# A change to a kernel

A Trainium2 kernel in Tile. Each change is traced through the code before it is run; then its result is given, and at the end why.

## The inputs

From the reference program:

~~~python
D_MODEL = 1024
BATCH = 1
SEQ = 128
DEPTH = 2
DEC_BATCH = 1
DEC_SEQ = 256
PAST_LEN = 128
GRID_W = 64
N_MIXERS = 2
N_S5_LAYERS = (DEPTH + 1) // 2
N_LRU_LAYERS = DEPTH // 2
S5_GROUP = 16
S5_GROUPS = D_MODEL // S5_GROUP
S5_STATE = 64
LRU_WIDTH = D_MODEL
LRU_BLOCKS = 16
LRU_BLOCK = LRU_WIDTH // LRU_BLOCKS
LRU_C = 8.0
CONV_W = 4
CONV_LEFT = 2
D_FF = 2816
ALPHA = (2.0 * DEPTH) ** 0.25
BETA = (8.0 * DEPTH) ** -0.25
LN_EPS = 1e-5
F32 = jnp.float32
kernel_name = "hybrid_s5_rglru_macaron_diffusion_step"
~~~

The reference program's inputs, by name, type and shape:

~~~text
x_prompt: float32 [1, 128, 1024]
x_sample: float32 [1, 256, 1024]
c: float32 [1, 1024]
state_s5: float32 [1, 1, 2, 2, 64, 64]
state_lru: float32 [1, 1, 2, 1024]
c_ctx: float32 [1024]
ada_w: float32 [2, 1024, 9216]
ada_b: float32 [2, 9216]
ln_g: float32 [2, 3, 1024]
ln_b: float32 [2, 3, 1024]
ffn_w_up: float32 [2, 2, 1024, 5632]
ffn_w_down: float32 [2, 2, 2816, 1024]
s5_w_in: float32 [1, 1024, 1024]
s5_a_re: float32 [1, 2, 64, 64]
s5_a_im: float32 [1, 2, 64, 64]
s5_log_dt: float32 [1, 2, 64]
s5_b_re: float32 [1, 64, 64, 16]
s5_b_im: float32 [1, 64, 64, 16]
s5_c_re: float32 [1, 64, 16, 64]
s5_c_im: float32 [1, 64, 16, 64]
s5_d: float32 [1, 1024]
s5_w_glu: float32 [1, 1024, 2048]
lru_w_in: float32 [1, 1024, 2048]
lru_conv_w: float32 [1, 4, 1024]
lru_conv_b: float32 [1, 1024]
lru_w_a: float32 [1, 2, 16, 64, 64]
lru_b_a: float32 [1, 2, 1024]
lru_w_x: float32 [1, 2, 16, 64, 64]
lru_b_x: float32 [1, 2, 1024]
lru_lambda: float32 [1, 2, 1024]
lru_w_out: float32 [1, 1024, 1024]
~~~

## The kernel

This version passes the check below. Parts that the changes do not touch are left out, as marked.

~~~python
from contextlib import ExitStack
import numpy as np
import concourse.bass as bass
from concourse import mybir
F32 = mybir.dt.float32
F32R = mybir.dt.float32r
I32 = mybir.dt.int32
ET = mybir.EngineType
AF = mybir.ActivationFunctionType
OP = mybir.AluOpType
PSUM = bass.MemoryType.PSUM
DRAM = bass.MemoryType.DRAM
D = 1024
NP, NS = 128, 256
N = NP + NS
KT = 8
FT = 22
ALPHA = 4.0 ** 0.25
EPS = 1e-5
Q = 8
NC_ = 49
ADA_BUFS = 3
ADA_VEC = [(0, 2, 2)] + [(1, s, kind) for s in range(3) for kind in range(3) if s < 2 or kind == 2]
# ... lines 24 to 29 stand in the diff
    ps, n = t.ap[0]
    n = n if np_ is None else np_
    return bass.AP(t.tensor, t.offset + p0 * ps + off, [[ps, n]] + [list(d) for d in dims])
def backbone(ctx, tc, a, o):
    nc = tc.nc
    V, S, G, PE = nc.vector, nc.scalar, nc.gpsimd, nc.tensor
    def pool(name, bufs=1, **k):
        return ctx.enter_context(tc.tile_pool(name=name, bufs=bufs, **k))
    def phase(st, name, side="left"):
        return st.enter_context(tc.tile_pool(name=name, bufs=1, side=side, reuse_waits="tile"))
    const = pool("const")
    rawp = pool("raw", 7)
    hip = pool("hi", 5)
    lop = pool("lo", 5)
    adp = pool("ada")
    evp = pool("ev", 2)
    act = pool("act")
    scr = pool("scr", 2)
    sml = pool("sml", 2)
    dram = pool("dram", space=DRAM)
    mmp = pool("mm", 6, space=PSUM)
    aux = pool("aux", 2, space=PSUM)
    def psum():
        return mmp.tile([128, 512], F32, name="mm", tag="mm")
    def psaux():
        return aux.tile([128, 512], F32, name="aux", tag="aux")
# ... lines 56 to 62 stand in the diff
            mod[l, s] = const.tile([128, 3, KT, 2], F32, name=f"mod{l}{s}")
    def ada_chunks():
        for l in range(2):
            for s in range(3):
                groups = [[(0, tp), (1, tp)] for tp in range(4)] if (l, s) == (0, 0) else \
                    [[(kind, tp) for tp in range(4)] for kind in (0, 1)]
                for group in groups + [[(2, tp) for tp in range(4)]]:
                    if (l, s, group[0][0]) in ADA_VEC:
                        vec_todo.extend((l, s, group[0][0], t) for t in range(KT))
                        continue
                    for j in range(len(group)):
                        for kh in range(2):
                            yield l, s, group, j, kh
    vec_todo = []
    ada_todo = list(ada_chunks())
    ada_loaded = []
# ... lines 79 to 83 left out
    def ada_room(pool, bufs):
        assert not any(x[2] for x in ada_loaded)
        ada_extra[:] = pool, bufs, 0
    def ada_load(cap=99, q=nc.gpsimd):
        while ada_todo and len(ada_loaded) < min(cap, ADA_BUFS + ada_extra[1]):
            extra = ada_extra[2] < ada_extra[1]
            pool = ada_extra[0] if extra else adp
            w = pool.tile([128, 4, 256], F32, name="adaw", tag="adaw", bufs=ada_extra[1] if extra else ADA_BUFS)
            ada_extra[2] += extra
            c = ada_todo.pop(0)
            l, s, group, j, kh = c
            kind, tp = group[j]
            q.dma_start(w, a["ada_w"][l, s, kind * 4 + tp, kh])
            ada_loaded.append((c, w, extra))
    def ada_fill(n=1, load=True, bank=psaux, flush=True):
        for _ in range(n):
            if not ada_loaded:
                return
            (l, s, group, j, kh), w, extra = ada_loaded.pop(0)
            ada_extra[2] -= extra
            if kh == 0:
                if flush:
                    ada_flush(bank)
                ada_acc[0] = bank()
            acc = ada_acc[0]
            for q in range(4):
                PE.matmul(acc[32 * q:32 * q + 32, :256], cond[:, kh * 4 + q, 6 - 2 * j:38 - 2 * j], w[:, q, :],
                          start=kh == 0, stop=kh == 1, tile_position=(0, 32 * q))
            if load:
                ada_load()
            if kh == 1:
                if j == 0:
                    ada_acc[1] = evp.tile([128, 256], F32, name="adae", tag="adae")
                    S.activation(ada_acc[1], acc[:, :256], AF.Copy)
# ... lines 118 to 121 left out
    def vec_pool():
        st = ExitStack()
        vec[3] = vp = phase(st, "vec")
        vec[:2] = vp.tile([128, 2, D], F32, name="cb"), vp.tile([128, 256], mybir.dt.bfloat16, name="dump")
        nc.sync.dma_start(vec[0], bass.AP(a["condr"].tensor, 0, [[0, 128], [1, 2 * D]]))
        S.activation(vec[0], vec[0], AF.Silu)
        return st
    def ada_vec():
        if not vec_todo:
            return
        l, s, kind, t = vec_todo.pop(0)
# ... lines 133 to 159 left out
    def ada_need(l, s, kinds=(0, 1, 2), tps=range(4)):
        while True:
# ... lines 162 to 166 left out
            elif any((l, s, *x) in need for p in ada_pend for x in p[2] if p[:2] == (l, s)) or not ada_loaded:
                ada_flush()
            else:
                ada_fill(load=ada_extra[0] is None)
                if ada_extra[0] is not None:
                    ada_load(len(ada_loaded) + len(ada_todo) - 64, q=nc.sync)
    def load_const(name):
        t = const.tile(list(a[name].shape), F32, name="c_" + name)
        nc.sync.dma_start(t, a[name])
        return t
    fst = ExitStack()
    ada_room(phase(fst, "ada0"), 6)
# ... lines 179 to 185 stand in the diff
            nc.sync.dma_start(r[:, k, :], a["x"][k])
    load_x(0, 1)
    posr = load_const("posr")
    zero = const.tile([1, 32], F32R, name="zero")
    G.memset(zero.bitcast(F32), 0.0)
    omean = const.tile([128, 1], F32, name="omean")
    G.memset(omean, 1.0 / D)
    hh = act.tile([128, KT, 392], F32R, name="hh")
    hl = act.tile([128, KT, 392], F32R, name="hl")
    lag = const.tile([128, 6, KT], F32, name="lag")
    lab = const.tile([128, 6, KT], F32, name="lab")
    def fetched(src, n):
        raw = rawp.tile([128, 1024], F32, name="raw", tag="raw")
        nc.sync.dma_start(raw[:, :n], src)
        return raw
    def split_raw(raw, n, E=S):
        hi = hip.tile([128, 1024], F32R, name="hi", tag="hi")
        lo = lop.tile([128, 1024], F32R, name="lo", tag="lo")
        if E is S:
            S.activation(hi[:, :n], raw[:, :n], AF.Copy)
        else:
            E.tensor_copy(hi[:, :n], raw[:, :n])
        V.tensor_tensor(lo[:, :n], raw[:, :n], hi[:, :n], op=OP.subtract)
        return hi, lo
    def stream(src, n):
        return split_raw(fetched(src, n), n)
# ... lines 212 to 216 left out
    def load_pairs(srcs):
        return [[stream(src[:, kh * 1024:kh * 1024 + 1024], 1024) for src in srcs] for kh in range(2)]
    def pairs(w, n, xh, xl, at={}):
        ps = [(psum(), psum()) for _ in w[0]]
        for k in range(KT):
            if k in at:
                at[k]()
            for i, t in enumerate(w[k // 4]):
                for ag in range(2):
                    mm3(ps[i][ag][:, :n], t, k % 4 * 256 + ag * 128, xh[:, k, :n], xl[:, k, :n], k == 0, k == KT - 1)
        return ps
    def load_singles(srcs):
        return [stream(src, 1024) for src in srcs]
    def singles(w, n, xh, xl, at={}):
        ps = [psum() for _ in w]
        for k in range(KT):
            if k in at:
                at[k]()
# ... lines 235 to 237 left out
    def params(i, t0=0, t1=KT, out=None):
        m = mod[divmod(i, 3)]
        if out is None:
            out = (sml.tile([128, KT, 2], F32, name="gs", tag="gs"), sml.tile([128, KT, 2], F32, name="bs", tag="bs"))
        gs, bs = out[0][:, t0:t1], out[1][:, t0:t1]
        V.tensor_scalar(gs, m[:, 1, t0:t1], 1.0, None, op0=OP.add)
        if i > 0:
            bc = lambda t: vw(t, (i - 1) * KT + t0, [[1, t1 - t0], [0, 2]])
            V.tensor_tensor(bs, gs, bc(ln_b), op=OP.mult)
            V.tensor_tensor(bs, bs, m[:, 0, t0:t1], op=OP.add)
            V.tensor_tensor(gs, gs, bc(ln_g), op=OP.mult)
# ... lines 249 to 251 left out
    def split_act(src, k, n):
        S.activation(hh[:, k, :n], src, AF.Copy)
        V.tensor_tensor(hl[:, k, :n], src, hh[:, k, :n], op=OP.subtract)
    def modulate(k, gs, bs):
        h = wtile()
        for c0, c1, g in COLS:
            S.activation(h[:, c0:c1], r[:, k, c0:c1], AF.Identity, bias=bs[:, k, g:g + 1], scale=gs[:, k, g:g + 1])
        split_act(h, k, N)
    class Norm:
        def __init__(self, i):
# ... lines 262 to 266 left out
            if i < 5:
                ada_need(*divmod(i + 1, 3), kinds=(0, 1))
                self.gs, self.bs = params(i + 1)
                pp = phase(self.st, f"pre{i}", side="right")
                self.ph = pp.tile([128, KT, NX], F32R, name="ph")
                self.pl = pp.tile([128, KT, NX], F32R, name="pl")
                for j, t in enumerate((self.gs, self.bs)):
                    hi, lo = (x[:, :, N + 2 * j:N + 2 * j + 2] for x in (self.ph, self.pl))
                    S.activation(hi, t, AF.Copy)
                    V.tensor_tensor(lo, t, hi, op=OP.subtract)
        def add(self, m):
            s1, s2 = self.sums
            if m == 0:
                V.tensor_copy(s1, r[:, 0, :])
                S.activation(s2, r[:, 0, :], AF.Square)
            else:
                sq = wtile()
                S.activation(sq, r[:, m, :], AF.Square)
                if self.i == 5 and m == KT - 1:
                    self.last = [(r[:, m, :], sq)]
                    return
                V.tensor_tensor(s1, s1, r[:, m, :], op=OP.add)
                V.tensor_tensor(s2, s2, sq, op=OP.add)
# ... lines 290 to 296 stand in the diff
            w = [load(srcs[j:j + n]) for j in range(0, len(srcs), n)]
            ps = group(w[0], NX, self.ph, self.pl, {4: self.stats})
            for j, x in enumerate(w[1:]):
                ps = ps + group(x, NX, self.ph, self.pl, {} if j else {2: self.spread})
            nxt = load(then)
            self.rest()
            return ps, nxt
        def stats(self):
            st = psaux()
            terms = [self.sums, *self.last]
            PE.matmul(st[:, 0:6], vw(zero, 0, [[0, 128]]), zero[:, 0:6], start=True, stop=False)
            for e, t in enumerate(terms):
# ... lines 309 to 312 left out
            t = lambda n, w=3: sml.tile([128, w], F32, name=n, tag=n)
            mv, t3, nv, yn = t("mv", 6), t("t3"), t("nv"), t("yn", 6)
            y3, nm = yn[:, 0:3], yn[:, 3:6]
            E = V if self.i == 5 else G
            S.activation(mv, st[:, 0:6], AF.Copy)
            E.tensor_tensor(t3, mv[:, 0:3], mv[:, 0:3], op=OP.mult)
            E.tensor_tensor(t3, mv[:, 3:6], t3, op=OP.subtract)
            E.tensor_scalar(t3, t3, 0.0, EPS, op0=OP.max, op1=OP.add)
            E.tensor_scalar(nv, t3, -0.5, None, op0=OP.mult)
            E.tensor_scalar(y3.bitcast(I32), t3.bitcast(I32), -0.5, float(0x5F3759DF), op0=OP.mult, op1=OP.add)
            for _ in range(3):
                E.tensor_tensor(t3, y3, y3, op=OP.mult)
                E.tensor_tensor(t3, t3, nv, op=OP.mult)
                E.tensor_scalar(t3, t3, 1.5, None, op0=OP.add)
                E.tensor_tensor(y3, t3, y3, op=OP.mult)
            E.tensor_scalar(nm, mv[:, 0:3], -1.0, None, op0=OP.mult)
            E.tensor_tensor(nm, nm, y3, op=OP.mult)
            hi, lo = (sml.tile([128, 6], F32R, name=n, tag=n) for n in ("sthi", "stlo"))
            E.tensor_copy(hi, yn)
            E.tensor_tensor(lo, yn, hi, op=OP.subtract)
            self.stat = hi, lo
        def spread(self):
            self.rs = scr.tile([128, N], F32, name="rs", tag="rs", bufs=1)
            self.ms = scr.tile([128, N], F32, name="ms", tag="ms", bufs=1)
            for j, dst in enumerate((self.rs, self.ms)):
# ... lines 338 to 342 left out
                S.activation(dst, ps[:, :N], AF.Copy)
        def rest(self):
            i = self.i
            for k in range(KT):
                V.tensor_tensor(r[:, k, :], r[:, k, :], self.rs, op=OP.mult)
                V.tensor_tensor(r[:, k, :], r[:, k, :], self.ms, op=OP.add)
                modulate(k, self.gs, self.bs)
                G.tensor_scalar(r[:, k, :], r[:, k, :], lag[:, i, k:k + 1], lab[:, i, k:k + 1],
                                op0=OP.mult, op1=OP.add)
        def final(self):
            i = self.i
            on = {k: G if k in (2, 5) else V for k in range(KT)}
            scale = lambda k: on[k].tensor_tensor(r[:, k, :], r[:, k, :], self.rs, op=OP.mult)
            with tc.manual_schedule(engines={ET.DVE, ET.Activation, ET.Pool}):
                scale(0)
                scale(2)
                scale(1)
                for k in (0, 1, 3, 2, 4, 6, 5, 7):
                    if k > 2:
                        scale(k)
                    on[k].tensor_tensor(r[:, k, :], r[:, k, :], self.ms, op=OP.add)
                    S.activation(r[:, k, :], r[:, k, :], AF.Identity, bias=ln_b[:, i, k:k + 1],
                                 scale=ln_g[:, i, k:k + 1])
                    nc.sync.dma_start(o["y"][k], r[:, k, :])
        def apply(self, ps):
            gw = sml.tile([128, 4], F32, name="gw", tag="gw", bufs=4)
# ... lines 369 to 371 left out
            for c0, c1, g in COLS:
                V.scalar_tensor_tensor(t[:, c0:c1], self.ms[:, c0:c1], gw[:, g:g + 1], t[:, c0:c1],
# ... lines 374 to 377 left out
    def ffn(i, splits, prev, side, before_last=None, first=None):
# ... lines 379 to 381 left out
        gate = sml.tile([128, KT, 2], F32, name="gate", tag="gate")
        nf0 = sum(splits[:1])
        zs = []
        def finish(z):
            zh = zp.tile([128, N], F32R, name="zh", tag="zh", bufs=max(splits))
            zl = zp.tile([128, N], F32R, name="zl", tag="zl", bufs=max(splits))
            S.activation(zh, z, AF.Copy)
            V.tensor_tensor(zl, z, zh, op=OP.subtract)
            zs.append((zh, zl))
        def evac(pa, pg):
            sl = scr.tile([128, N], F32, name="sl", tag="sl")
            z = wtile()
            S.activation(sl, pg[:, :N], AF.Silu)
            V.tensor_tensor(z, sl, pa[:, :N], op=OP.mult)
            finish(z)
        def evac_pre(pa, pg):
# ... lines 398 to 400 left out
            for c0, c1, g in COLS:
                S.activation(sl[:, c0:c1], tg[:, c0:c1], AF.Silu, bias=bg[g])
            for c0, c1, g in COLS:
                V.scalar_tensor_tensor(ta[:, c0:c1], ta[:, c0:c1], ba[g], sl[:, c0:c1], op0=OP.add, op1=OP.mult)
            finish(ta)
        with ExitStack() as st:
            f0 = 0
            up = lambda f: a["up"][l, s, f]
            for si, nf in enumerate(splits):
                zs.clear()
                f = f0
                if si == 0:
                    if prev is None:
                        f = 3
                        pss = first(lambda kh: [stream(up(j)[:, kh * 1024:kh * 1024 + 1024], 1024) for j in range(f)])
                        zp = phase(st, f"z{i}")
                        for ps in pss:
                            evac(*ps)
                    else:
                        zp = phase(st, f"z{i}")
                        f = 2
                        pss, w = prev.pre(load_pairs, pairs, [up(j) for j in range(f)], 1, [up(f)])
                        for ps in pss:
                            evac_pre(*ps)
                        prev.close()
# ... lines 426 to 432 stand in the diff
                    G.tensor_scalar(gate, mod[l, s3][:, 2], 0.5, None, op0=OP.mult)
                if si == last:
                    if before_last is not None:
                        before_last()
                    norm = Norm(i)
                for m in range(KT):
                    ps = psum()
                    ws = [stream(a["down"][l, s, m, :, (f0 + k0) * 128:(f0 + min(k0 + 8, nf)) * 128],
                                 (min(k0 + 8, nf) - k0) * 128) for k0 in range(0, nf, 8)]
                    for k in range(nf):
                        if k in (0, 3, 6):
                            side()
                        mm3(ps[:, :N], ws[k // 8], k % 8 * 128, zs[k][0], zs[k][1], k == 0, k == nf - 1)
                    for c0, c1, g in COLS:
                        V.scalar_tensor_tensor(r[:, m, c0:c1], ps[:, c0:c1], gate[:, m, g:g + 1], r[:, m, c0:c1],
                                               op0=OP.mult, op1=OP.add)
                    if si == last:
                        norm.add(m)
                f0 += nf
        return norm
# ... lines 453 to 461 left out
    def vexp(out, x, k, p):
        V.tensor_scalar(x, x, -87.0, 88.0, op0=OP.max, op1=OP.min)
        V.tensor_scalar(k, x, 1.4426950408889634, MAGIC, op0=OP.mult, op1=OP.add)
        V.tensor_scalar(k, k, MAGIC, None, op0=OP.subtract)
# ... lines 466 to 471 left out
        V.tensor_tensor(p, p, x, op=OP.mult)
        V.tensor_tensor(p, p, x, op=OP.mult)
        V.tensor_tensor(p, p, x, op=OP.add)
        V.tensor_scalar(p, p, 1.0, None, op0=OP.add)
        V.tensor_scalar(k, k, MAGIC + 127.0, None, op0=OP.add)
        V.tensor_scalar(k.bitcast(I32), k.bitcast(I32), 23, None, op0=OP.logical_shift_left)
        V.tensor_tensor(out, p, k, op=OP.mult)
    def s5_tables(gp_):
# ... lines 480 to 485 left out
        are, aim, ldt = par[:, 0:64], par[:, 64:128], par[:, 128:192]
        dt, mag, ang, kq, rr, z, sn, cs, t0, t1 = [gp_.tile([128, 64], F32, name=f"s5t{j}") for j in range(10)]
        vexp(dt, ldt, t0, t1)
        V.tensor_tensor(z, dt, are, op=OP.mult)
        vexp(mag, z, t0, t1)
        V.tensor_tensor(ang, dt, aim, op=OP.mult)
        yield
        V.tensor_scalar(t0, ang, 2.0 / np.pi, MAGIC, op0=OP.mult, op1=OP.add)
        V.tensor_scalar(kq, t0, MAGIC, None, op0=OP.subtract)
# ... lines 495 to 497 left out
        V.tensor_tensor(z, rr, rr, op=OP.mult)
        V.tensor_scalar(t0, z, -1.9515295891e-4, 8.3321608736e-3, op0=OP.mult, op1=OP.add)
        V.tensor_tensor(t0, t0, z, op=OP.mult)
        V.scalar_tensor_tensor(t0, t0, -1.6666654611e-1, z, op0=OP.add, op1=OP.mult)
        V.tensor_tensor(t0, t0, rr, op=OP.mult)
        V.tensor_tensor(sn, t0, rr, op=OP.add)
        V.tensor_scalar(t0, z, 2.443315711809948e-5, -1.388731625493765e-3, op0=OP.mult, op1=OP.add)
        V.tensor_tensor(t0, t0, z, op=OP.mult)
        V.scalar_tensor_tensor(t0, t0, 4.166664568298827e-2, z, op0=OP.add, op1=OP.mult)
        V.tensor_tensor(t0, t0, z, op=OP.mult)
        V.scalar_tensor_tensor(t0, z, -0.5, t0, op0=OP.mult, op1=OP.add)
        V.tensor_scalar(cs, t0, 1.0, None, op0=OP.add)
        V.tensor_scalar(t0, kq, 0.25, -0.375, op0=OP.mult, op1=OP.add)
        V.tensor_scalar(t0, t0, MAGIC, None, op0=OP.add)
        V.tensor_scalar(t0, t0, MAGIC, None, op0=OP.subtract)
        V.scalar_tensor_tensor(kq, t0, -4.0, kq, op0=OP.mult, op1=OP.add)
        V.tensor_scalar(t0, kq, 2.0, None, op0=OP.is_equal)
        V.tensor_scalar(t1, kq, 0.0, None, op0=OP.is_equal)
        V.tensor_tensor(t1, t1, t0, op=OP.subtract)
        V.tensor_scalar(t0, kq, 3.0, None, op0=OP.is_equal)
        V.tensor_scalar(ang, kq, 1.0, None, op0=OP.is_equal)
        V.tensor_tensor(ang, ang, t0, op=OP.subtract)
        V.tensor_tensor(rr, sn, t1, op=OP.mult)
        V.tensor_tensor(z, cs, ang, op=OP.mult)
        V.tensor_tensor(rr, rr, z, op=OP.add)
        V.tensor_tensor(z, cs, t1, op=OP.mult)
        V.tensor_tensor(t0, sn, ang, op=OP.mult)
        V.tensor_tensor(z, z, t0, op=OP.subtract)
        pw = gp_.tile([128, 2, 9, 64], F32, name="s5pw", tag="gch", bufs=2)
        G.memset(pw[:, 0, 0, :], 1.0)
        G.memset(pw[:, 1, 0, :], 0.0)
# ... lines 529 to 533 left out
        def cmul(outr, outi, ar, ai, br, bi, dims):
# ... lines 535 to 537 left out
            V.tensor_tensor(outr, p[0], p[1], op=OP.subtract)
# ... lines 539 to 541 left out
        for h in (1, 2, 4):
            P = lambda ri, e: vw(pw, ri * 576 + e * 64, [[64, h], [1, 64]])
            B = lambda ri: vw(pw, ri * 576 + h * 64, [[0, h], [1, 64]])
            cmul(P(0, h + 1), P(1, h + 1), P(0, 1), P(1, 1), B(0), B(1), [[64, h], [1, 64]])
        V.tensor_tensor(t0, are, are, op=OP.mult)
        V.tensor_tensor(t1, aim, aim, op=OP.mult)
        V.tensor_tensor(t0, t0, t1, op=OP.add)
# ... lines 549 to 551 left out
        V.tensor_tensor(t0, mag, are, op=OP.mult)
        V.tensor_tensor(t1, ang, aim, op=OP.mult)
        V.tensor_tensor(t0, t0, t1, op=OP.add)
        V.tensor_tensor(sn, t0, dt, op=OP.mult)
        V.tensor_tensor(t0, ang, are, op=OP.mult)
        V.tensor_tensor(t1, mag, aim, op=OP.mult)
        V.tensor_tensor(t0, t0, t1, op=OP.subtract)
        V.tensor_tensor(cs, t0, dt, op=OP.mult)
# ... lines 560 to 565 left out
        for ri in range(2):
# ... lines 567 to 570 left out
            G.memset(pg[0:64, ri, 9], 0.0)
            G.memset(pg[64:128, ri, 0], 0.0)
        yield
        def build_e(ch):
# ... lines 575 to 580 left out
            G.memset(bb[:, :, 64:80], 0.0)
# ... lines 582 to 584 left out
            cmul(ov(0), ov(1), qv(sn), qv(cs), bv(0), bv(1), [[16, 4], [1, 16]])
            E = gp_.tile([128, 4, 2, 128], F32, name="s5E", tag="ech")
            pv = lambda ri: vw(pe, ri * 512 + g0, [[1, 4], [64, 8], [0, 16]])
            bv = lambda ri: vw(bb, ri * 80, [[16, 4], [0, 8], [1, 16]])
            ov = lambda ri: vw(E, ri * 128, [[256, 4], [16, 8], [1, 16]])
            cmul(ov(0), ov(1), pv(0), pv(1), bv(0), bv(1), [[128, 4], [16, 8], [1, 16]])
            return bc, ncr, bb, E
        def build_g(ch, bc, ncr):
# ... lines 593 to 600 left out
            V.tensor_tensor(ov(0), p[0], p[1], op=OP.subtract)
            p = vw(tq, 0, [[160, 4], [16, 10], [1, 16]])
            G.tensor_tensor(ov(1), cv(ncr, 0), pv(1), op=OP.mult)
            G.tensor_tensor(p, cv(bc, 3), pv(0), op=OP.mult)
            G.tensor_tensor(ov(1), ov(1), p, op=OP.subtract)
            nc.gpsimd.dma_start(gd[ch].rearrange("p (b c) -> p b c", c=128), vw(Gt, 16, [[160, 8], [1, 128]]))
            return Gt
        def store_e(ch, E):
            eo = gp_.tile([128, 1024], F32, name="s5eo", tag="eo")
            for j in range(2):
                pt = psum()
                for b in range(4):
                    PE.transpose(pt[:, b * 128:b * 128 + 128], E[:, j * 2 + b // 2, b % 2, :], ident)
                S.activation(eo[:, j * 512:j * 512 + 512], pt, AF.Copy)
                yield
            nc.gpsimd.dma_start(etd[ch], eo)
        def taps(ch, bb, Gt):
            kx = (psum(), psum())
            for ri in range(2):
                for d in range(2):
                    for q in range(4):
                        PE.matmul(kx[d][32 * q:32 * q + 32, 0:128], bb[64 * d:64 * d + 64, ri, q * 16:q * 16 + 32],
                                  Gt[64 * d:64 * d + 64, q, ri, 32 * d:32 * d + 128],
                                  start=ri == 0, stop=ri == 1, tile_position=(64 * d, 32 * q))
            ks = gp_.tile([128, 240], F32, name="s5ks", tag="ks")
            S.activation(ks[:, 0:128], kx[1][:, 0:128], AF.Copy)
            S.activation(ks[:, 128:240], kx[0][:, 16:128], AF.Copy)
            V.tensor_tensor(ks[:, 112:128], ks[:, 112:128], kx[0][:, 0:16], op=OP.add)
            V.scalar_tensor_tensor(ks[:, 112:128], mask, dsk[:, ch:ch + 1], ks[:, 112:128], op0=OP.mult, op1=OP.add)
# ... lines 630 to 636 stand in the diff
            nxt = build_e(ch + 1) if ch < 15 else None
            yield
            taps(ch, cur[2], Gt)
            yield
            if nxt:
                Gt = build_g(ch + 1, *nxt[:2])
            cur = nxt
            yield
        for s in range(Q):
            nc.gpsimd.dma_start(td[16 * s:16 * s + 16],
                                kd.rearrange("(g j) c -> j g c", j=32)[0:16, :, (7 - s) * 16:(7 - s) * 16 + 128])
        yield
    gen = [None]
    def beside(slots, n, soon=0, nvec=0):
        c = [0, 0]
        n += nvec
        def side():
            c[0] += 1
            if gen[0] is None and c[0] > slots:
                return
            if c[1] < n and (c[0] * n >= (c[1] + 1) * slots or c[1] < soon and c[0] % 2 == 0):
                c[1] += 1
                (ada_vec if c[1] <= nvec else ada_fill)()
            elif gen[0] is not None:
                with tc.high_priority(offset=-120):
                    next(gen[0], None)
        return side
    est = ExitStack()
    early = []
    def s5(i, prev):
        l, s3 = divmod(i, 3)
        with ExitStack() as st:
            sa = phase(st, "s5a")
            Ut = sa.tile([128, 64 * NC_ + 16], F32, name="s5U")
            G.memset(Ut[:, 64 * NC_:], 0.0)
# ... lines 672 to 679 left out
            def proj(h, pre, before_last=None):
                if pre:
                    ps, nxt[0] = prev.pre(load_singles, singles, [sin(j) for j in range(4)], 2, [sin(4), sin(5)])
                else:
                    ps = singles(nxt[0], N, hh, hl) + singles(load_singles([sin(6), sin(7)]), N, hh, hl)
                for m in range(4 * h, 4 * h + 4):
                    j = m % 4
                    stg = stage()
                    G.memset(stg[:, :, 16:17], 0.0)
# ... lines 689 to 695 left out
                    if pre:
                        S.activation(stg[:, :, 17:49], ins, AF.Identity, bias=b[1])
                    else:
                        S.activation(stg[:, :, 17:49], ins, AF.Copy)
# ... lines 700 to 706 left out
            with ExitStack() as st2:
# ... lines 708 to 711 left out
                G.memset(sb[:, 0], 0.0)
                def on_act(o, i):
                    S.activation(o, i, AF.Copy)
                def inputs(b):
                    if b < 4:
                        et = early[b]
                    else:
                        et = rawp.tile([128, 1024], F32, name="raw", tag="raw")
# ... lines 720 to 727 left out
                    src = lambda c0, n, d: vw(px, c0, [[2 * CP, 4], [CP, 2], [1, n]], 64 * d, 64)
# ... lines 729 to 733 left out
                def steps(E, g0, n):
                    for k in range(32):
                        f0, ns = (k, 2) if k < 16 else (17 + k, 1)
                        av = lambda j: vw(a8, j * 128 + g0, [[0, ns], [64, 2], [1, n]])
                        sv = lambda o, d: vw(sb, f0 * 128 + g0 + o, [[17 * 128, ns], [d, 2], [1, n]])
                        new = wtile if E is V else (lambda: sp.tile([128, 4 * n], F32, name="s5p", tag="p", bufs=2))
                        p1, p2 = (vw(new(), 0, [[2 * n, ns], [n, 2], [1, n]]) for _ in range(2))
                        yield E.tensor_tensor(p1, av(0), sv(0, 64), op=OP.mult)
                        yield E.tensor_tensor(p2, av(1), sv(64, -64), op=OP.mult)
                        yield E.tensor_tensor(sv(128, 64), sv(128, 64), p1, op=OP.add)
                        yield E.tensor_tensor(sv(128, 64), sv(128, 64), p2, op=OP.add)
                al = {}
                def al_tiles():
                    for m in range(8):
                        p_, tag = ((hip, "hi"), (lop, "lo"))[m % 2]
                        al[m] = p_.tile([128, 1024], F32R, name="al", tag=tag).bitcast(F32)
                        G.memset(al[m][:, NC_ * 16:], 0.0)
                def align(copy, m, c0, n, s0, dr, d):
                    copy(vw(al[m], c0 * 16, [[16, n], [8, 2], [1, 8]], 64 * d, 64),
                         vw(sb, s0 * 128 + m * 8, [[128 * dr, n], [64, 2], [1, 8]], 64 * d, 64))
                def direct(m):
                    py = psum() if m < 6 else psaux()
                    tt = rawp.tile([128, 1024], F32, name="raw", tag="raw")
# ... lines 757 to 762 left out
                def outputs(m, py):
                    gt = [rawp.tile([128, 1024], F32, name="raw", tag="raw") for _ in range(2)]
                    for j in range(2):
                        nc.sync.dma_start(gt[j], gd[m * 2 + j])
                    for g in range(8):
                        for ri in range(2):
                            c0 = ((g % 4) * 2 + ri) * 128
                            PE.matmul(py[:, g * CP:g * CP + CP], gt[g // 4][:, c0:c0 + 128],
                                      vw(al[m], ri * 8 + g, [[16, CP]]), start=False, stop=g == 7 and ri == 1)
                    Y = sp.tile([128, 8, NC_], F32, name="s5Y", tag="Y", bufs=3)
                    S.activation(Y, vw(py, 0, [[CP, 8], [1, NC_]]), AF.Gelu_apprx_tanh)
# ... lines 774 to 778 left out
                with tc.manual_schedule(engines={ET.Pool}):
                    proj(1, False, al_tiles)
                    with tc.manual_schedule(engines={ET.DVE, ET.Activation, ET.SP}):
# ... lines 782 to 788 left out
                        def split(m, e):
                            if e == 0:
                                S.activation(hh[:, m, :392], yc[m], AF.Copy)
                            else:
                                V.tensor_tensor(hl[:, m, :392], yc[m], hh[:, m, :392], op=OP.subtract)
                        blocks = ((V, 0, 24), (G, 24, 12), (V, 36, 28))
                        for b in range(16):
                            inputs(b)
                            for _, g0, n in blocks:
# ... lines 798 to 803 left out
                        ada_load(6, nc.sync)
                        first, second, third = (steps(*x) for x in blocks)
                        for j in range(128 + 4 * LAG):
                            if j < 128:
                                next(first)
                            if j >= 4 * LAG:
                                next(third)
                        for _ in second:
# ... lines 812 to 832 left out
        ada_load()
        gate = mod[l, s3][:, 2]
        with ExitStack() as st:
            sg_ = phase(st, "s5g")
            norm = None
            def evac(m, pa, pg):
                sg = sg_.tile([128, 392], F32, name="sg", tag="sg", bufs=2)
                S.activation(sg, pg[:, :392], AF.Sigmoid)
                V.tensor_tensor(sg, sg, pa[:, :392], op=OP.mult)
                for c0, cn, k0, g in ((0, 16, 0, 0), (128, 32, 17, 1)):
                    rv = vw(r, m * N + c0, [[Q, cn], [1, Q]])
                    V.scalar_tensor_tensor(rv, vw(sg, k0, [[1, cn], [NC_, Q]]), gate[:, m, g:g + 1], rv,
                                           op0=OP.mult, op1=OP.add)
            side = beside(8 + 4 * 2, 0)
            for m0, n, ks in ((0, 3, range(8)), (3, 1, (0, 2, 4, 6)), (4, 1, (0, 2, 4, 6)), (5, 1, ()), (6, 1, ()), (7, 1, ())):
                w = load_pairs([a["s5glu"][m0 + j] for j in range(n)])
                pss = pairs(w, 392, hh, hl, {k: side for k in ks})
                if m0 == 0:
                    ada_need(l, s3)
                if m0 == 4:
                    norm = Norm(i)
                for j, ps in enumerate(pss):
                    evac(m0 + j, *ps)
                for m in {4: (0, 1, 2), 5: (3, 4), 6: (5, 6), 7: (7,)}.get(m0, ()):
                    norm.add(m)
        return norm
    lrp = {}
    lst = ExitStack()
    def lru_params():
        lp = phase(lst, "lrup", side="right")
# ... lines 863 to 870 left out
        V.tensor_tensor(t[1], lam, t[0], op=OP.min)
        vexp(t[1], t[1], t[2], t[3])
        V.tensor_scalar(t[2], t[1], 2.0, None, op0=OP.add)
        V.reciprocal(t[2], t[2])
        V.tensor_tensor(t[1], t[1], t[2], op=OP.mult)
        V.tensor_tensor(t[2], t[1], t[1], op=OP.mult)
# ... lines 877 to 880 left out
        V.tensor_tensor(t[3], t[3], t[1], op=OP.mult)
        V.tensor_scalar(t[0], t[0], 0.0, None, op0=OP.max)
        V.scalar_tensor_tensor(t[0], t[3], 2.0, t[0], op0=OP.mult, op1=OP.add)
        V.tensor_scalar(s4, t[0], 4.0, None, op0=OP.mult)
        V.tensor_scalar(n8, t[0], -8.0, None, op0=OP.mult)
        lrp.update(par=par, cw=cw, s4=s4, n8=n8)
    def lru(i, prev):
# ... lines 888 to 893 left out
        gt = la.tile([128, KT, N], F32, name="lgt")
# ... lines 895 to 897 left out
        def conv(m, t, b=None):
            if b is not None:
                for c0, c1, g in COLS:
                    S.activation(t[:, c0:c1], t[:, c0:c1], AF.Identity, bias=b[g])
            S.activation(xc[:, m], t[:, :N], AF.Identity, bias=cw[:, 4, m:m + 1], scale=cw[:, 2, m:m + 1])
        def taps(m, t):
            x = xc[:, m]
            for k in (0, 1, 3):
                for c0, c1, _ in COLS:
                    lo, hi = c0 + max(0, 2 - k), c1 - max(0, k - 2)
                    V.scalar_tensor_tensor(x[:, lo:hi], t[:, lo + k - 2:hi + k - 2], cw[:, k, m:m + 1], x[:, lo:hi],
                                           op0=OP.mult, op1=OP.add)
        R, GI, W, LW = {}, {}, {}, {}
        def gate_weights(m):
            LW[m] = rawp.tile([128, 2, 2, 2, 128], F32, name="raw", tag="raw")
            nc.sync.dma_start(LW[m], a["lruw"][m])
        def gates(mm):
            for d in range(2):
                R[mm, d] = lb.tile([128, N], F32, name="lR", tag="lR", bufs=11)
                GI[mm, d] = lb.tile([128, N], F32, name="lG", tag="lG", bufs=11)
                for ax, (dst, bias) in enumerate(((R[mm, d], ba), (GI[mm, d], bx))):
                    ps = psum()
                    PE.matmul(ps[:, :N], LW[mm // 2][:, mm % 2, d, ax, :], xc[:, mm], start=True, stop=True)
                    S.activation(dst, ps[:, :N], AF.Sigmoid, bias=bias[:, d, mm:mm + 1])
            for d in range(2):
                G.tensor_tensor(GI[mm, d], GI[mm, d], xc[:, mm], op=OP.mult)
        def decay(mm):
            for d in range(2):
                W[mm, d] = lb.tile([128, N], F32, name="lW", tag="lW", bufs=5) if d else xc[:, mm]
                A = R[mm, d]
                S.activation(W[mm, d], A, AF.Tanh, scale=s4[:, d, mm:mm + 1])
            for d in range(2):
                A = R[mm, d]
                S.activation(A, A, AF.Exp, scale=n8[:, d, mm:mm + 1])
        def root(mm):
            for d in range(2):
                S.activation(W[mm, d], W[mm, d], AF.Sqrt)
        def scan(mm, E=V):
            w, A, B = ([x[mm, d] for d in range(2)] for x in (W, R, GI))
            for d in range(2):
                V.scalar_tensor_tensor(w[d], A[d], 1.0, w[d], op0=OP.add, op1=OP.mult)
            for d in range(2):
                V.tensor_tensor(B[d], B[d], w[d], op=OP.mult)
            for c0, c1, g in COLS:
                for d in range(2):
                    h = h0[:, d, mm:mm + 1] if g else 0.0
                    q = (lambda x: x[:, c0:c1]) if d == 0 else (lambda x: vw(x, c1 - 1, [[-1, c1 - c0]]))
                    V.tensor_tensor_scan(q(w[d]), q(A[d]), q(B[d]), h, op0=OP.mult, op1=OP.add)
            for d in range(2):
                e = NP - 1 if d == 0 else 0
                G.tensor_copy(fin[:, d, mm:mm + 1], w[d][:, e:e + 1])
# ... lines 949 to 960 stand in the diff
        with tc.manual_schedule(engines={ET.DVE, ET.Activation}):
            ps45 = prod(w[:2])
            gate_weights(0)
            gate_weights(1)
            r8 = [raw(8), raw(9)]
            x = {j: prev.apply(ps[j]) for j in range(2)}
            conv(0, *x[0])
            conv(1, *x[1])
            taps(0, x[0][0])
            x[2] = prev.apply(ps[2])
            taps(1, x[1][0])
            conv(2, *x[2])
            ps67 = prod(w[2:])
            w8 = two(r8)
            r10 = [raw(10)]
# ... lines 976 to 981 left out
            r10.append(raw(11))
# ... lines 983 to 986 left out
            gelu(8, prod(w8))
            for j in range(2):
                conv(6 + j, ps67[j])
            w10 = two(r10)
            gates(0)
            gates(1)
            ada_fill(2)
            for j in range(2):
                taps(6 + j, ps67[j])
            gates(2)
            gates(3)
            r12 = [raw(12), raw(13)]
            p10 = prod(w10)
# ... lines 1000 to 1029 stand in the diff
            decay(5)
            out_split(2)
            out_split(3)
            decay(6)
            decay(7)
            root(4)
            root(5)
# ... lines 1037 to 1043 stand in the diff
            scan(6, G)
            out_split(5)
            scan(7)
            out_split(6)
            out_split(7)
        nc.sync.dma_start(o["lru"], fin)
        st.close()
        lst.close()
        gate = mod[l, s3][:, 2]
        ada_need(l, s3)
        norm = None
        ws = [w16, load_singles([lout(4)])]
        for m0, n in ((0, 4), (4, 1), (5, 1), (6, 1), (7, 1)):
            psm = singles(ws.pop(0), N, hh, hl, {} if m0 else {k: lambda: ada_fill(2) for k in (4, 5, 6)})
            if m0 + n < 7:
                ws.append(load_singles([lout(m0 + n + 1)]))
            if norm is None:
                norm = Norm(i)
            for j, ps in enumerate(psm):
                m = m0 + j
                for c0, c1, g in COLS:
                    V.scalar_tensor_tensor(r[:, m, c0:c1], ps[:, c0:c1], gate[:, m, g:g + 1], r[:, m, c0:c1],
                                           op0=OP.mult, op1=OP.add)
                norm.add(m)
        return norm
    gst = ExitStack()
    def gen_done():
        for _ in gen[0]:
            pass
        gen[0] = None
        gst.close()
        ep = phase(est, "s5e", side="right")
# ... lines 1076 to 1082 left out
        out[0] = params(0, 2 * tp, 2 * tp + 2, out[0])
        for k in (2 * tp, 2 * tp + 1):
            v = r[:, k, NP:N].rearrange("p (a b) -> p a b", b=64)
            pos = vw(posr, k * 4, [[1, 4], [0, 64]]) if k < 4 else vw(posc[0], (k - 4) * 64, [[0, 4], [1, 64]])
            V.tensor_tensor(v, v, pos, op=OP.add)
            modulate(k, *out[0])
            V.tensor_scalar(r[:, k, :], r[:, k, :], ALPHA, None, op0=OP.mult)
    def first(load):
        w = [load(0), None]
        load_x(2, 3)
        ada_load(8, nc.sync)
        at = {0: lambda: enter(0), 1: lambda: enter(1), 3: lambda: enter(2), 5: lambda: enter(3)}
# ... lines 1095 to 1107 stand in the diff
    identr = const.tile([128, 128], F32R, name="ident")
    ident = identr.bitcast(F32)
    ln_g = const.tile([128, 6, KT], F32, name="c_ln_g")
    ln_b = const.tile([128, 6, KT], F32, name="c_ln_b")
    with tc.manual_schedule(engines={ET.PE}):
        gen[0] = s5_tables(phase(gst, "s5gen", side="right"))
        norm = ffn(0, (8, 7, 7), None, beside(125, 42, 9), gen_done, first)
        V.tensor_scalar(lag, ln_g, ALPHA, None, op0=OP.mult)
# ... lines 1116 to 1123 stand in the diff
        norm.stats()
        norm.spread()
        norm.final()
def _layout(inp):
    f = lambda k: np.asarray(inp[k])
# ... lines 1129 to 1137 stand in the diff
    A["sel"] = sel
    A["ident"] = np.eye(128, dtype=np.float32)
    quarter = D // 4
    omega = (1.0 / (np.float32(10000.0) ** (np.arange(quarter, dtype=np.float32) / np.float32(quarter)))).astype(np.float32)
    emb = lambda n: (lambda g: np.concatenate([np.sin(g), np.cos(g)], -1))(
        np.arange(n, dtype=np.float32)[:, None] * omega[None, :])
    A["posr"] = emb(NS // 64).T.reshape(4, 128, NS // 64).transpose(1, 0, 2)
    A["posc"] = emb(64).T.reshape(4, 128, 64).transpose(1, 0, 2)
# ... lines 1146 to 1152 stand in the diff
    A["up"] = f("ffn_w_up").reshape(2, 2, KT, 128, 2, FT, 128).transpose(0, 1, 5, 3, 2, 4, 6).reshape(2, 2, FT, 128, 2048)
    A["down"] = f("ffn_w_down").reshape(2, 2, FT, 128, KT, 128).transpose(0, 1, 4, 3, 2, 5).reshape(2, 2, KT, 128, FT * 128)
    two = lambda w, n: w.reshape(KT, 128, n, 2, 128).transpose(2, 1, 3, 0, 4).reshape(n, 128, 2048)
    A["s5in"] = two(f("s5_w_in")[0].reshape(D, KT, 8, 16).swapaxes(2, 3), 4)
    A["s5glu"] = f("s5_w_glu")[0].reshape(KT, 8, 16, 2 * D).swapaxes(1, 2).reshape(KT, 128, 2, KT, 128).transpose(3, 1, 0, 2, 4).reshape(KT, 128, 2048)
    A["lruin"] = two(f("lru_w_in")[0], 8)
    A["lruout"] = two(f("lru_w_out")[0], 4)
    gp = lambda v: v.transpose(0, 2, 1).reshape(128, 64)
    ldt = np.broadcast_to(f("s5_log_dt")[0][:, :, None], (2, 64, 64))
    A["s5a"] = np.concatenate([gp(f("s5_a_re")[0]), gp(f("s5_a_im")[0]), gp(ldt)], 1)
    gb = lambda v: np.concatenate([v.transpose(1, 0, 2).reshape(64, 16, 4, 16)] * 2, 0)
    ct = lambda v: gb(v.transpose(0, 2, 1))
    A["s5bc"] = np.stack([gb(f("s5_b_re")[0]), gb(f("s5_b_im")[0]), ct(f("s5_c_re")[0]), ct(f("s5_c_im")[0])],
                         0).transpose(2, 1, 0, 3, 4).reshape(16, 128, 4, 64)
    dsk = np.zeros((4, 32, 16), np.float32)
    dsk[:, :16] = f("s5_d")[0].reshape(16, 4, 16).transpose(1, 2, 0)
    A["s5d"] = dsk.reshape(128, 16)
    mask = np.zeros((4, 32, 16), np.float32)
    mask[:, :16] = np.eye(16, dtype=np.float32)
    A["s5mask"] = mask.reshape(128, 16)
    A["s5s0"] = f("state_s5")[0, 0].transpose(0, 3, 1, 2).reshape(128, 2, 64)
    ch = lambda v: v.reshape(-1, KT, 128).transpose(2, 0, 1)
    A["lrupar"] = np.stack([ch(f("lru_lambda")[0]), ch(f("lru_b_a")[0]), ch(f("lru_b_x")[0]), ch(f("state_lru")[0, 0]),
                            ], 1)
    A["lruconv"] = np.concatenate([ch(f("lru_conv_w")[0]), ch(f("lru_conv_b")[0])], 1)
    w = np.zeros((KT, 2, 2, 128, 128), np.float32)
    for ax, k in enumerate(("lru_w_a", "lru_w_x")):
        v = f(k)[0].reshape(2, KT, 2, 64, 64)
        for b in range(2):
            w[:, :, ax, 64 * b:64 * b + 64, 64 * b:64 * b + 64] = v[:, :, b].transpose(1, 0, 2, 3)
    A["lruw"] = w.reshape(4, 2, 2, 2, 128, 128).transpose(0, 4, 1, 2, 3, 5)
    return {k: np.ascontiguousarray(v, dtype=np.float32) for k, v in A.items()}
_OUTS = {"y": (KT, 128, N), "s5": (128, 2, 64), "lru": (128, 2, KT)}
def kernel(**inputs):
# ... lines 1187 to 1197 left out
    y = res["out_y"].reshape(D, N).T
    yp = np.ascontiguousarray(y[:NP])[None]
    ys = np.ascontiguousarray(y[NP:])[None]
    s5 = res["out_s5"].reshape(2, 64, 2, 64).transpose(0, 2, 3, 1)[None, None]
    lru = res["out_lru"].transpose(1, 2, 0).reshape(1, 1, 2, D)
    return yp, ys, np.ascontiguousarray(s5), np.ascontiguousarray(lru)
~~~

## The check

Each version is built for the chip and then run in the instruction-level simulator with its race detector on. The run must end, and the outputs must be finite and agree with the reference within bounds. A version can fail by a data race, a semaphore race, a deadlock, NaN or inf, wrong values, a read of memory that it has not written, or a refusal by the build. The simulator fills memory that was never written with NaN and refuses most reads of bytes that still belong to an earlier tile. Tile gives a tile its slot at its first write; tiles of one tag take their slots in the order in which the code first writes them, while other ready work may be reordered; a deadlock over slots is found when the kernel is built.

## Change 1, to the kernel above

~~~diff
--- before.py
+++ after.py
@@ -24,6 +24,9 @@
 NX = N + 4
 CP = 64
 LAG = 22
+OSV = 1, 1, 1, 1, 0, 0, 0, 0
+PRO = 3
+SK = 0
 ADAS = 4, 2
 COLS = ((0, NP, 0), (NP, N, 1))
 def vw(t, off, dims, p0=0, np_=None):
@@ -56,7 +59,9 @@
     def wtile():
         return scr.tile([128, N], F32, name="w", tag="w", bufs=4)
     cond = const.tile([128, KT, 38], F32, name="cond")
-    nc.sync.dma_start(cond, a["cond"])
+    G.memset(cond, 0.0)
+    cs = sml.tile([128, KT, 2], F32, name="cs", tag="gs")
+    nc.sync.dma_start(cs, a["cond"])
     mod = {}
     for l in range(2):
         for s in range(3):
@@ -179,7 +184,7 @@
     ada_load(4, nc.sync)
     sel = load_const("sel")
     ada_b = load_const("ada_b")
-    S.activation(cond, cond, AF.Silu)
+    S.activation(cond[:, :, 6:8], cs, AF.Silu)
     r = act.tile([128, KT, N], F32, name="r")
     def load_x(*ks):
         for k in ks:
@@ -290,7 +295,7 @@
             if self.i < 5:
                 w = wtile()
                 for c0, c1, g in COLS:
-                    V.tensor_scalar(w[:, c0:c1], r[:, m, c0:c1], self.gs[:, m, g:g + 1], None, op0=OP.mult)
+                    S.activation(w[:, c0:c1], r[:, m, c0:c1], AF.Copy, scale=self.gs[:, m, g:g + 1])
                 S.activation(self.ph[:, m, :N], w, AF.Copy)
                 V.tensor_tensor(self.pl[:, m, :N], w, self.ph[:, m, :N], op=OP.subtract)
         def pre(self, load, group, srcs, n, then):
@@ -426,7 +431,10 @@
                         evac(*pairs(w, N, hh, hl)[0])
                         f += 1
                 while f < f0 + nf:
-                    evac(*pairs(load_pairs([up(f)]), N, hh, hl, {k: side for k in (0, 2, 4, 6)})[0])
+                    w = load_pairs([up(f)])
+                    if not ada_loaded:
+                        ada_load(q=nc.sync)
+                    evac(*pairs(w, N, hh, hl, {k: side for k in (0, 2, 4, 6)[:SK if i and f + 1 == f0 + nf else 4]})[0])
                     f += 1
                 if si == 0:
                     ada_need(l, s3)
@@ -630,7 +638,7 @@
             nc.gpsimd.dma_start(kd[ch * 128:ch * 128 + 128], ks)
         cur = build_e(0)
         Gt = build_g(0, *cur[:2])
-        for _ in range(5):
+        for _ in range(9):
             yield
         for ch in range(16):
             yield from store_e(ch, cur[3])
@@ -949,12 +957,16 @@
             E.tensor_tensor(w[0], w[0], w[1], op=OP.add)
             E.tensor_tensor(gt[:, mm, :], gt[:, mm, :], w[0], op=OP.mult)
         def out_split(mm):
-            split_act(gt[:, mm, :], mm, N)
+            if OSV[mm]:
+                V.tensor_copy(hh[:, mm, :N], gt[:, mm, :])
+                V.tensor_tensor(hl[:, mm, :N], gt[:, mm, :], hh[:, mm, :N], op=OP.subtract)
+            else:
+                split_act(gt[:, mm, :], mm, N)
         def gelu(m0, ps):
             for j, p in enumerate(ps):
                 S.activation(gt[:, m0 - 8 + j, :], p[:, :N], AF.Gelu_apprx_tanh)
-        def two(raws):
-            return [split_raw(x, 1024, G) for x in raws]
+        def two(raws, E=G):
+            return [split_raw(x, 1024, E) for x in raws]
         ps, w = prev.pre(load_singles, singles, [lin(j) for j in range(4)], 2, [lin(j) for j in range(4, 8)])
         raw = lambda m: fetched(lin(m) if m < 16 else lout(m - 16), 1024)
         prod = lambda w: singles(w, N, hh, hl)
@@ -1000,30 +1012,31 @@
             w12 = two(r12)
             for mm in range(4):
                 decay(mm)
+            r14 = [raw(14), raw(15)]
+            r16 = [raw(16)]
             gate_weights(2)
             gate_weights(3)
-            r14 = [raw(14), raw(15)]
+            p12 = prod(w12)
+            w14 = two(r14)
+            w16 = two(r16, V)
             root(0)
             scan(0)
             root(1)
             scan(1)
             root(2)
             root(3)
-            p12 = prod(w12)
             gelu(10, p10)
-            w14 = two(r14)
             gelu(12, p12)
             scan(2)
             gates(4)
             gates(5)
             ada_fill(2)
-            r16 = [raw(j) for j in range(16, 20)]
+            r16 = [raw(j) for j in range(17, 20)]
             gates(6)
             gates(7)
-            w16 = two(r16[:1])
             scan(3)
             p14 = prod(w14)
-            w16 += two(r16[1:3])
+            w16 += two(r16[:2], V)
             decay(4)
             out_split(0)
             out_split(1)
@@ -1037,7 +1050,7 @@
             root(6)
             root(7)
             gelu(14, p14)
-            w16 += two(r16[3:])
+            w16 += two(r16[2:])
             scan(4, G)
             scan(5, G)
             out_split(4)
@@ -1095,13 +1108,15 @@
         load_x(4, 5, 6, 7)
         posc.append(load_const("posc"))
         w[1] = load(1)
+        with tc.high_priority(offset=-120):
+            for _ in range(PRO):
+                next(gen[0])
+        ps = pairs(w, N, hh, hl, at)
         eye = scr.tile([128, N], F32, name="eye", tag="rs", bufs=1)[:, :128]
         for t, n in ((eye, "ident"), (ln_g, "ln_g"), (ln_b, "ln_b")):
             nc.sync.dma_start(t, a[n])
         G.tensor_copy(identr, eye)
-        ps = pairs(w, N, hh, hl, at)
         ada_room(None, 0)
-        ada_load()
         fst.close()
         return ps
     posc = []
@@ -1116,8 +1131,8 @@
         V.tensor_scalar(lab, ln_b, ALPHA, None, op0=OP.mult)
         norm = s5(1, norm)
         with vec_pool():
-            norm = ffn(2, (11, 11), norm, beside(124, 0, 0, 28))
-            norm = ffn(3, (11, 11), norm, beside(124, 6, 0, len(vec_todo) - KT), lru_params)
+            norm = ffn(2, (11, 11), norm, beside(116 + 2 * SK, 0, 0, 28))
+            norm = ffn(3, (11, 11), norm, beside(116 + 2 * SK, 6, 0, len(vec_todo) - KT), lru_params)
         norm = lru(4, norm)
         with vec_pool():
             norm = ffn(5, (11, 11), norm, beside(30, 0, 0, KT))
@@ -1129,9 +1144,9 @@
     A = {}
     x = np.concatenate([f("x_prompt")[0], f("x_sample")[0]], 0)
     A["x"] = x.T.reshape(KT, 128, N)
-    cond = np.zeros((38, D), np.float32)
-    cond[6], cond[7] = f("c_ctx"), f("c")[0]
-    A["cond"] = cond.reshape(38, KT, 128).transpose(2, 1, 0)
+    c2 = np.stack([f("c_ctx"), f("c")[0]])
+    A["cond"] = c2.reshape(2, KT, 128).transpose(2, 1, 0)
+    A["condr"] = c2.reshape(1, 2 * D)
     sel = np.zeros((128, 8), np.float32)
     for j in range(8):
         sel[j::32, j] = 1.0
@@ -1146,7 +1161,6 @@
     A["ada_b"] = f("ada_b").reshape(6, 24, 128).transpose(2, 0, 1)
     A["ln_g"] = f("ln_g").reshape(6, KT, 128).transpose(2, 0, 1)
     A["ln_b"] = f("ln_b").reshape(6, KT, 128).transpose(2, 0, 1)
-    A["condr"] = np.stack([f("c_ctx"), f("c")[0]]).reshape(1, 2 * D)
     A["ada_t"] = np.stack([f("ada_w")[l, :, (s * 3 + kind) * D:(s * 3 + kind + 1) * D].T.reshape(KT, 128, 1024)
                            for l, s, kind in ADA_VEC])
     A["ada_w"] = f("ada_w").reshape(2, 2, 4, 128, 3, 12, 256).transpose(0, 4, 5, 1, 3, 2, 6)
~~~

### Trace

1. Hunks in order.
 - New constants `OSV`, `PRO`, `SK`.
 - `cond` is memset by GpSimd, and `cs` (pool `sml`, tag `gs`) takes the DMA.
 - Silu writes `cond[:, :, 6:8]`.
 - `Norm.add` scales with ScalarE into the `w` tile.
 - The `ffn` loop splits off `load_pairs`, adds a conditional `ada_load`, and cuts side calls by `SK`.
 - Generator idle yields go from 5 to 9.
 - `out_split` may use VectorE, and `two` gets an engine argument.
 - The `lru` middle is reordered (tags `raw`, `hi`, `lo`, `mm`).
 - `first` advances the generator three times, moves the `ident`/`ln` loads after `pairs`, and drops `ada_load()`.
 - `beside` slots become 116.
 - The host `cond` is [128, 8, 2] and `condr` moves.

2. Conditioning. `c2.reshape(2, KT, 128).transpose(2, 1, 0)` is [128, 8, 2], the shape of `cs`. Silu writes columns 6 and 7, where the old host array had its rows. The other 36 columns were Silu(0)=0 and are now memset. `ada_fill` slices `6 - 2 * j:38 - 2 * j`; for j=3 that is 0:32, all inside the memset. The later tracked write orders after the memset. `cs` has the size of a `gs` tile and one reader, so a slot of the two comes back before `Norm` needs it.

3. `Norm.add`. `S.activation(w[:, c0:c1], r[...], AF.Copy, scale=self.gs[:, m, g:g + 1])`: ScalarE accepts a [128,1] pointer scale, and bias stays at its default. The two column ranges 0:128 and 128:384 cover `w` before the next Copy reads it. Whether the builder restricts Copy with a pointer scale is not something the Trainium skill says; its page "ScalarE activation tables" mentions special Copy operand handling without forbidding this, and keeps bias and scale as immediates or pointers for any table. Some doubt stays here.

4. Could the ada stream run dry after `ada_load()` is removed? Chunks: (0,0) gives 16+8, (0,1) gives 24, (0,2) gives 16, (1,2) gives 16: 80. In `first`, `ada_need` reloads to `len(ada_loaded) + len(ada_todo) - 64`, so 16 chunks are consumed, the list is empty and 64 remain. The next consumer is `side` in the `while f < f0 + nf` loop (f=3), and `if not ada_loaded: ada_load(q=nc.sync)` stands before it. Three tiles fit `ADA_BUFS`, all earlier ones consumed. After that `ada_fill` reloads by itself. The empty-list loop in `ada_need` is not reached.

5. Side counts. Old for ffn 2 or 3: 8\*4 + 11\*4 + 2\*8\*3 = 124. With `SK`=0 the last `up` of each split drops 4: 116, equal to `116 + 2 * SK`. At c=116, 116\*28 >= 28\*116 holds, so 28 vector steps are reached. In ffn(3), 6 fills follow the vector steps, also by c=116.

6. Does ffn(5), still `beside(30, 0, 0, KT)`, lose a step before the gate is read? Only 28 calls now precede `ada_need(l, s3)`: 28\*8=224 gives 7 of 8 at 30 each. The branch of `ada_need` that treats vector work is left out. In the passing code, though, ffn(2) reached the same call with 32\*28=896, less than 8\*124=992, so 7 of its 8 steps for (0,2,2) were done and the call had to finish the last. Thus the unseen branch drains such work; ffn(2) now leaves two, ffn(5) one, both inside `with vec_pool()`. ffn(3) takes `len(vec_todo) - KT`, computed at the call, so (1,1,2) is finished before the pool closes.

7. Generator in `first`. `gen[0]` is set before `ffn` is called. Three steps get at most past `build_e(0)`/`build_g(0)` by the printed yields; a `PE.transpose` with `ident` comes only after nine further yields. `identr` is written by `G.tensor_copy(identr, eye)` at the end of `first`, before any `side` call. `ln_g`/`ln_b` are first read for i>0 by `Norm(0)`, later still. Space: the generator's pool, opened before `ffn` is called, coexists with `ada0`, 6\*4096 = 24576 bytes, as it did before the change. Later it coexists with `z0`: 2\*8\*1536 = 24576 bytes. The peak on that side does not grow. `eye` in tag `rs` (one buffer) is released before `spread`.

8. `lru` raw slots (7). Write order is LW0, LW1, 8, 9, 10, 11, 12, 13, 14, 15, 16, LW2, LW3, 17, 18, 19. Even if the slots were taken cyclically, 13 would need LW0 (gates 0 and 1, earlier), 14 LW1 (gates 2 and 3, earlier), 16 would need 9, LW2 10, LW3 11, 17 and 18 would need 12 and 13 (split in `w12`), 19 would need 14 (split in `w14`). Every release precedes in code. LW2 is written before `gates(4)` reads it.

9. `hi`/`lo` slots (5). `w12` 2, `w14` 2, `w16` 1 make 5; they need only `w10` released, which `p10` does. 17 and 18 need `p12`; 19 and `lout(4)` need `p14`. All stand earlier. At the end four from `w16` plus one make 5. `r16[:2]` is 17, 18 and `r16[2:]` is 19, so `w16` holds `lout` 0..3 in order.

10. Manual orders. TensorE: p10, p12, gates 4/5, fills, gates 6/7, p14, the same as before. PSUM `mm`: p10 and p12 hold 4 of 6, and both gelus precede gates(4) on ScalarE. Could VectorE, now holding the `w14`/`w16` splits ahead of `scan(0)`, block something they need? They need DMAs, GpSimd copies and p10; p10 needs no scan. R index 11, first written in gates(5), needs `R[0,0]`, freed by `scan(0)`, which comes earlier in code.

11. `out_split` 0..3 on VectorE overwrites `hh[:, mm]`, which p14 reads. p14 is traced earlier, so the WAR wait is tracked. p14 needs gates 4..7 and `w14`, none of which sits after those splits on VectorE. `gt[:, mm]` for 0..3 is finished by scans 0..3 on VectorE. The output is F32R from a copy, and the subtraction reads it back, so hi+lo still equals the source. Splits 4..7 stay as they were.

12. Weighing. No unordered access, missing writer or slot cycle was found. The riskiest new access is the VectorE write of `hh` in `out_split` against p14's reads, closed by `p14 = prod(w14)` standing earlier in tracked order with no dependency back. Leftover doubt lies in Copy with a pointer scale and in the unseen branch of `ada_need`. The forecast is that the version passes.

Verdict before the run: it passes the check (chance of passing: 88 in 100).

### Result

The version passed the check.

## Why change 1 passed

A near version deadlocked:

~~~text
DeadlockException: Deadlock detected!
Tile adaw_5908 (needed by I-5909, InstDMACopy from kernel.py::99) is waiting for a slot of tag 'adaw' (without tag= or offset=, a tile's tag is its name) of pool 'ada' (bufs=3); all of that tag's slots are held by adaw_3705, adaw_3813, adaw_3947.
Tile aux_5029 (needed by I-5032, InstMatmult from kernel.py::762) is waiting for a slot of tag 'aux' (without tag= or offset=, a tile's tag is its name) of pool 'aux' (bufs=2); all of that tag's slots are held by aux_3942, aux_5017.
[cut]
~~~

From that version to this one (the hunks that bear on the fault; 8 others are left out):

~~~diff
--- before.py
+++ after.py
@@ -102,5 +104,4 @@
         for _ in range(n):
             if not ada_loaded:
-                ada_load()
                 return
             (l, s, group, j, kh), w, extra = ada_loaded.pop(0)
@@ -431,5 +432,8 @@
                         f += 1
                 while f < f0 + nf:
-                    evac(*pairs(load_pairs([up(f)]), N, hh, hl, {k: side for k in (0, 2, 4, 6)[:SK if i and f + 1 == f0 + nf else 4]})[0])
+                    w = load_pairs([up(f)])
+                    if not ada_loaded:
+                        ada_load(q=nc.sync)
+                    evac(*pairs(w, N, hh, hl, {k: side for k in (0, 2, 4, 6)[:SK if i and f + 1 == f0 + nf else 4]})[0])
                     f += 1
                 if si == 0:
~~~

The riskiest part is removing `ada_load()` from `first`. `ada_need` leaves the loaded list empty there, with 64 chunks still queued. `beside(125, 42, 9)` grants exactly 42 `ada_fill` calls. The passing version refills the list before the first `side` call with `if not ada_loaded: ada_load(q=nc.sync)`, so all 42 calls consume a chunk. Chunks come in `kh` 0/1 pairs sharing one `aux` bank, so 42 closes 21 pairs.

In the near version the empty branch of `ada_fill` ran `ada_load()` and then `return`. One counted call was spent on loading. Only 41 chunks were consumed, and the 21st pair stayed open when `s5` began. The message fits: `aux_3942` is held, likely the open `kh == 0` bank, with `adaw_3947` loaded just after it. `direct(m)` takes `psum()` for m below 6 and `psaux()` for 6 and 7, so it needs both `aux` slots. `aux_5017` and `aux_5029` are likely those two.

TensorE is under `manual_schedule`. The `kh == 1` matmuls that would free the bank come later in its order, and the three held `adaw` tiles wait behind the same block. The deciding rules come from the code's counts and two-slot pool, and the message confirms the wait. Eight other hunks also differ between the versions and are not printed here; the two shown are enough to change the count from 41 to 42.

The trace in hindsight. The forecast was right. Step 4 came closest: it found the list empty with 64 chunks left and quoted the refill that stands before `side`. It stopped at supply. It never counted 42 calls against chunk pairs, nor noticed that an open pair holds one of the two `aux` slots `direct` needs, so the real risk was closed only by half. Step 12 named the VectorE split of `hh` as riskiest, while the near run points to the refill.

Steps 6 and 7 rested partly on left-out lines (a branch of `ada_need`, yields of the generator). The pass settles, for the build and simulator, that Copy with a pointer scale is accepted and that the vector work is drained; it settles nothing about the chip.

To carry over. When a prefetch is moved or removed in a stream consumed by a fixed number of side calls, check that no counted call is spent on an empty list. Then check that the number of chunks consumed leaves no paired accumulation holding a PSUM slot that the next phase needs.
